# A change to a kernel

A Trainium2 kernel in Tile. Each change is traced through the code before it is run; then its result is given, and at the end why.

## The inputs

From the reference program:

~~~python
D_MODEL = 1024
BATCH = 1
SEQ = 256
DEPTH = 2
N_MIXERS = 4
HEAD_DIM = 64
N_HEADS_GROUP = D_MODEL // (N_MIXERS * HEAD_DIM)
GROUP_WIDTH = N_HEADS_GROUP * HEAD_DIM
MIX_WIDTH = N_MIXERS * GROUP_WIDTH
Q_BLK = 128
GRID_W = 64
NA_ROWS = 8
NA_COLS = 16
DIFF_QK_DIM = HEAD_DIM // 2
DIL_PATTERNS = ((128, 1), (512, 4), (2048, 16))
MLA_Q_RANK = D_MODEL // 4
MLA_KV_RANK = D_MODEL // 8
MLA_NOPE = HEAD_DIM
MLA_ROPE = HEAD_DIM // 2
MLA_V = HEAD_DIM
ROPE_THETA = 10000.0
T5_BUCKETS = 32
T5_MAX_DIST = 1024
T5_HEADS = 2 * N_HEADS_GROUP
D_FF = ((8 * D_MODEL + 3 * 256 - 1) // (3 * 256)) * 256
IN_WIDTH = 9 * GROUP_WIDTH + MLA_Q_RANK + MLA_KV_RANK + MLA_ROPE
EPS = 1e-6
SB_HEADS = D_MODEL // HEAD_DIM
SW_Q_HEADS = D_MODEL // HEAD_DIM
SW_KV_HEADS = max(1, SW_Q_HEADS // 8)
SW_GROUP = SW_Q_HEADS // SW_KV_HEADS
SW_IN = (SW_Q_HEADS + 2 * SW_KV_HEADS) * HEAD_DIM
WINDOW = 128
BLOCK = 128
ROPE_THETA_2 = 500000.0
ROT_DIM = HEAD_DIM // 4
N_MIXERS_2 = 2
def setup_inputs(seed=0):
    out = dict(first_inputs(seed))
    for name, value in second_inputs(seed + 1).items():
        if name != "x":
            out[name + "_2"] = value
    return out
def setup_inputs(seed=0):
    import zlib
    import numpy as np
    out = dict(_drawn_inputs(seed))
    spreads = {}
    factors = {'na_rpb': 3.742,
     'mla_q_norm': 8.0,
     'mla_kv_norm': 5.839,
     'norm_gains_2': 2.668,
     'sw_q_gain_2': 8.0,
     'sw_k_gain_2': 8.0,
     'sw_sinks_2': 125.171}
    for name, (base, spread) in spreads.items():
        noise = np.random.default_rng([zlib.crc32(name.encode()), seed]).standard_normal(out[name].shape)
        drawn = base * np.exp(spread * noise) if base else spread * noise
        out[name] = __import__('jax').numpy.asarray(drawn.astype(out[name].dtype))
    for name, factor in factors.items():
        out[name] = (out[name] * factor).astype(out[name].dtype)
    return out
~~~

## The kernel

This version passes the check below. Parts that the changes do not touch are left out, as marked.

~~~python
import math
from contextlib import ExitStack
import numpy as np
import concourse.bass as bass
import concourse.tile as tile
from concourse import mybir
from concourse._compat import with_exitstack
F32 = mybir.dt.float32
F32R = mybir.dt.float32r
BF16 = mybir.dt.bfloat16
I32 = mybir.dt.int32
AF = mybir.ActivationFunctionType
ALU = mybir.AluOpType
PSUM = bass.MemoryType.PSUM
D = 1024
S = 256
DEPTH = 2
NF = 22
DFF = NF * 128
# ... lines 20 to 39 stand in the diff
                for j in range(2):
                    add((tag, "v", j), name, idx, 4 * j, 4, vc, 256)
            else:
                c = qc if part == "q" else kc
                for j in range(2):
                    add((tag, part, j), name, idx, 0, 8, c + 128 * j, 128)
    for l in range(DEPTH):
        for j in range(4):
            add((("low", l), j), "w_in", (l,), 2 * j, 2, 2304, 416)
# ... lines 49 to 72 left out
C_ID = 0
C_NA = C_ID + 128
C_SW = C_NA + 64
C_NU = C_SW + 384
C_FL = C_NU + 128
# ... lines 78 to 84 left out
R_QG = 0
# ... lines 86 to 90 left out
R_SU = R_MK + 256
# ... lines 92 to 126 left out
def two_pi_parts():
    parts, rest = [], 2 * math.pi
    for _ in range(4):
        m, e = math.frexp(rest)
        part = math.ldexp(math.floor(m * 256), e - 8)
# ... lines 132 to 136 left out
def kernel_body(ctx: ExitStack, tc: tile.TileContext, x_in, wst, gains, rows, pos, rpb, t5, cst_in, out):
    nc = tc.nc
    PE, ACT, DVE, POOL = nc.tensor, nc.scalar, nc.vector, nc.gpsimd
    pc = ctx.enter_context(tc.tile_pool(name="const", bufs=1))
    wk = ctx.enter_context(tc.tile_pool(name="work", bufs=2))
    pp = ctx.enter_context(tc.tile_pool(name="psum", bufs=4, space=PSUM))
    units = weight_units()
    chunks = []
    at = 0
    slot = []
    for c0 in range(0, len(units), UNITS_PER_CHUNK):
        group = units[c0:c0 + UNITS_PER_CHUNK]
        o = 0
        for u in group:
            slot.append((len(chunks), o, u[4] * u[6]))
            o += u[4] * u[6]
        chunks.append((at, o))
        at += 128 * o
    index = {u[0]: n for n, u in enumerate(units)}
# ... lines 156 to 162 stand in the diff
        nc.sync.dma_start(out=t, in_=wst[off:off + 128 * n].rearrange("(p n) -> p n", p=128))
        raw[c] = t
    def split_piece(n):
        ch, o, w = slot[n]
        while done["load"] <= min(ch + RAW_BUFS - 1, len(chunks) - 1):
            load_chunk(done["load"])
            done["load"] += 1
        hi = wk.tile([128, w], F32R, name="wh", tag="wh", bufs=W_BUFS)
        lo = wk.tile([128, w], F32R, name="wl", tag="wl", bufs=W_BUFS)
        src = raw[ch][:, o:o + w]
        ACT.activation(out=hi, in_=src, func=AF.Copy)
        DVE.tensor_tensor(out=lo, in0=src, in1=hi.bitcast(F32), op=ALU.subtract)
        split[n] = (hi, lo)
        if n + 1 == len(slot) or slot[n + 1][0] != ch:
            del raw[ch]
    def ahead(n):
        while done["split"] <= min(n, len(units) - 1):
            split_piece(done["split"])
            done["split"] += 1
    def unit(key):
# ... lines 183 to 193 stand in the diff
    hh = pc.tile([128, 2, 8, 128], F32R, name="hh")
    hl = pc.tile([128, 2, 8, 128], F32R, name="hl")
    mhalf = pc.tile([128, 8], F32, name="mhalf")
    ident = cst[:, C_ID:C_ID + 128]
    flip = cst[:, C_FL:C_FL + 128]
# ... lines 199 to 205 left out
        return wk.tile([128, w], F32, name=name, tag=name, bufs=4)
    def gbank(name):
        return pp.tile([128, 512], F32, name=name, tag="g", bufs=4)
    def dbank(name):
        return pp.tile([128, 512], F32, name=name, tag="d", bufs=4)
    def bc(ap, shape):
        return ap.to_broadcast(shape)
    def rstd_of(v, w):
        y = small(8, "ry")
        POOL.tensor_tensor(out=y[:, :w], in0=v, in1=mhalf[:, :w], op=ALU.pow)
        t = small(8, "rt")
        DVE.tensor_tensor(out=t[:, :w], in0=y[:, :w], in1=y[:, :w], op=ALU.mult)
        DVE.tensor_tensor(out=t[:, :w], in0=t[:, :w], in1=v, op=ALU.mult)
        DVE.tensor_scalar(out=t[:, :w], in0=t[:, :w], scalar1=-0.5, scalar2=1.5, op0=ALU.mult, op1=ALU.add)
        z = small(8, "rz")
# ... lines 221 to 230 stand in the diff
            jk = wk.tile([128, 512], F32, name="junk", tag="t", bufs=3)
            ACT.activation(out=jk, in_=x[:, i, j * 512:(j + 1) * 512], func=AF.Square, accum_out=ss[:, j:j + 1])
        v = small(1, "sv")
# ... lines 234 to 253 stand in the diff
            DVE.tensor_tensor(out=x[:, i, sl], in0=ps, in1=x[:, i, sl], op=ALU.add)
        else:
            DVE.scalar_tensor_tensor(out=x[:, i, sl], in0=ps, scalar=scale, in1=x[:, i, sl], op0=ALU.mult, op1=ALU.add)
    def mm3(ps, lh, ll, rh, rl, first, last):
        PE.matmul(ps, lhsT=lh, rhs=rh, start=first, stop=False)
        PE.matmul(ps, lhsT=ll, rhs=rh, start=False, stop=False)
        PE.matmul(ps, lhsT=lh, rhs=rl, start=False, stop=last)
    def gemm_a(key, ps):
        wh, wl = unit(key)
        for k in range(8):
            sl = slice(k * 128, (k + 1) * 128)
            mm3(ps, wh[:, sl], wl[:, sl], hh[:, :, k, :], hl[:, :, k, :], k == 0, k == 7)
# ... lines 266 to 275 stand in the diff
                    k = u * nk + kk
                    sl = slice(kk * n, (kk + 1) * n)
# ... lines 278 to 295 stand in the diff
    def act_tiles():
        return (wk.tile([128, 256], F32R, name="ah", tag="ah", bufs=8),
                wk.tile([128, 256], F32R, name="al", tag="al", bufs=8))
# ... lines 299 to 331 stand in the diff
            if t < n:
                tasks[t][0]()
            fill()
            if 0 <= t - 1 < n:
                tasks[t - 1][1]()
            fill()
# ... lines 338 to 340 left out
    class Filler:
# ... lines 342 to 355 left out
        def until(self, mark):
            while mark not in self.seen:
                assert self.step(), mark
    def softmax_rows(ps, widths, t, mn, p, sm, bias, start=None):
        for b, (sl, bb) in enumerate(zip(widths, bias)):
            DVE.tensor_tensor_reduce(out=t[:, sl], in0=ps[:, sl], in1=bb, scale=-1.0,
                                     scalar=1e30 if start is None else start,
                                     op0=ALU.add, op1=ALU.min, accum_out=mn[:, b:b + 1])
            ACT.activation(out=p[:, sl], in_=t[:, sl], func=AF.Exp, scale=-1.0, bias=mn[:, b:b + 1],
                           accum_out=sm[:, b:b + 1])
    HALVES = (slice(0, 256), slice(256, 512))
# ... lines 367 to 389 stand in the diff
                for j in range(2):
                    yield from gemm_a((("mix", l, m), part, j), ps[:, j * 256:(j + 1) * 256])
                t = wk.tile([128, 2, 256], F32, name="qk", tag="qk", bufs=6)
                ACT.activation(out=t.rearrange("p a b -> p (a b)"), in_=ps, func=AF.Copy,
                               scale=scale if part == "q" else 1.0)
                store[m] = t
            ps = dbank("v")
            yield from gemm_b([(("mix", l, m), "v", j) for j in range(2)], [ps[:, 0:256], ps[:, 256:512]], 256, 4)
            t = wk.tile([128, 2, 256], F32, name="v", tag="v", bufs=3)
            ACT.activation(out=t.rearrange("p a b -> p (a b)"), in_=ps, func=AF.Copy)
            vt[m] = t
            yield ("qkv", m)
# ... lines 402 to 421 stand in the diff
            yield from qkv_fill(0, 0.125)
            yield from qkv_fill(2, 0.125)
            yield from out_fill()
        fill = Filler(all_fill())
        lows = [(("low", l), j) for j in range(4)]
# ... lines 427 to 429 left out
        def low(i):
            ps = dbank("low")
            for u, key in enumerate(lows):
                wh, wl = unit(key)
                for kk in range(2):
                    k = 2 * u + kk
                    sl = slice(kk * 416, (kk + 1) * 416)
# ... lines 437 to 443 stand in the diff
            ACT.activation(out=jk[:, 256:384], in_=ps[:, 256:384], func=AF.Square, accum_out=ss[:, 1:2])
            v = small(2, "sw")
            DVE.tensor_scalar(out=v[:, 0:1], in0=ss[:, 0:1], scalar1=1.0 / 256, scalar2=EPS, op0=ALU.mult, op1=ALU.add)
            DVE.tensor_scalar(out=v[:, 1:2], in0=ss[:, 1:2], scalar1=1.0 / 128, scalar2=EPS, op0=ALU.mult, op1=ALU.add)
            r = rstd_of(v, 2)
            c = wk.tile([128, 384], F32, name="cqn", tag="p", bufs=3)
            DVE.scalar_tensor_tensor(out=c[:, 0:256], in0=ps[:, 0:256], scalar=r[:, 0:1],
                                     in1=row[:, R_MQ + 256 * l:R_MQ + 256 * (l + 1)], op0=ALU.mult, op1=ALU.mult)
# ... lines 452 to 458 stand in the diff
                DVE.tensor_tensor(out=t[:, j], in0=src, in1=cs, op=ALU.mult)
            def four(ap):
                return ap.unsqueeze(1).to_broadcast([128, 4, 16])
            POOL.tensor_tensor(out=kc[:, :, 64:80], in0=four(t[:, 0, 0, :]), in1=four(t[:, 1, 1, :]), op=ALU.subtract)
            POOL.tensor_tensor(out=kc[:, :, 80:96], in0=four(t[:, 0, 1, :]), in1=four(t[:, 1, 0, :]), op=ALU.add)
            kcat.append(kc)
            return c
# ... lines 466 to 470 left out
        def up(i):
            ps = dbank("uq")
            wh, wl = unit((("uq", l), 0))
            for k in range(2):
                sl = slice(k * 384, (k + 1) * 384)
                mm3(ps[:, 0:384], cqh[:, i, k, :], cql[:, i, k, :], wh[:, sl], wl[:, sl], k == 0, k == 1)
            p2 = dbank("ukv")
            vh, vl = unit((("ukv", l), 0))
            mm3(p2, cqh[:, i, 2, :], cql[:, i, 2, :], vh, vl, True, True)
# ... lines 480 to 486 stand in the diff
            t = wk.tile([128, 2, 4, 2, 16], F32, name="rtq", tag="rtq", bufs=1)
            for j in range(2):
                cs = cst[:, C_RQ + 32 * i + 16 * j:C_RQ + 32 * i + 16 * j + 16]
                cs = cs.unsqueeze(1).unsqueeze(1).to_broadcast([128, 4, 2, 16])
                DVE.tensor_tensor(out=t[:, j], in0=q3[:, :, 64:96].rearrange("p h (a b) -> p h a b", a=2), in1=cs, op=ALU.mult)
            POOL.tensor_tensor(out=qc[:, :, 64:80], in0=t[:, 0, :, 0, :], in1=t[:, 1, :, 1, :], op=ALU.subtract)
            POOL.tensor_tensor(out=qc[:, :, 80:96], in0=t[:, 0, :, 1, :], in1=t[:, 1, :, 0, :], op=ALU.add)
# ... lines 494 to 496 left out
            qcat.append(qc)
        def cat_t(cat, store, hp):
            ps = gbank("tp")
            for h in range(2):
                for i in range(2):
                    o = (2 * h + i) * 128
                    PE.transpose(ps[0:96, o:o + 128], cat[i][:, 2 * hp + h, :], ident)
            t = wk.tile([128, 2, 256], F32, name="qk", tag="qk", bufs=6)
# ... lines 505 to 520 stand in the diff
            fill(1)
        vt[3] = v3
        state = {}
        def scores(m, h, c=None):
            ps = gbank("s")
            for i in range(2):
                if m == 3:
                    q, k, pr = qt[3, h // 2][:, h % 2], kt[3, h // 2][:, h % 2], slice(0, 96)
# ... lines 529 to 536 left out
            if m == 3:
                DVE.tensor_reduce(out=mn, in_=ps.rearrange("p (a b) -> p a b", a=2), axis=mybir.AxisListType.X, op=ALU.max)
                DVE.tensor_scalar(out=mn, in0=mn, scalar1=-1.0, scalar2=None, op0=ALU.mult)
                for i in range(2):
                    ACT.activation(out=p[:, HALVES[i]], in_=ps[:, HALVES[i]], func=AF.Exp, bias=mn[:, i:i + 1],
                                   accum_out=sm[:, i:i + 1])
            else:
# ... lines 544 to 550 stand in the diff
                softmax_rows(ps, HALVES, t, mn, p, sm, bias)
            DVE.reciprocal(out=rc, in_=sm)
            return p, rc
        def transposes(p, name):
            ps = gbank(name)
# ... lines 556 to 559 left out
            pt = wk.tile([128, 512], F32, name="pt", tag="pt", bufs=2)
            ACT.activation(out=pt, in_=ps, func=AF.Copy)
            return pt
        def plain_head(m, h):
# ... lines 564 to 573 left out
            def s3():
                pt = state.pop((m, h))
# ... lines 576 to 587 left out
        def diff_head(h):
# ... lines 589 to 602 left out
            def s3():
                pt = state.pop((1, h))
# ... lines 605 to 619 left out
                    on = wk.tile([128, 512], F32, name="on", tag="p", bufs=3)
# ... lines 621 to 641 left out
        last = plain_head(0, 1)
# ... lines 643 to 645 left out
            diff_out()
        tasks[-1] = (s1, s2, s3b)
# ... lines 648 to 658 stand in the diff
            gen = gemm_b(keys, [ps[:, 0:256], ps[:, 256:512]], 256, 4)
            yield next(gen)
            yield next(gen)
            if g == 0:
                yield "tile0"
            yield from gen
            t = wk.tile([128, 2, 256], F32, name="v", tag="v", bufs=3)
            ACT.activation(out=t.rearrange("p a b -> p (a b)"), in_=ps, func=AF.Copy)
            vt[g] = t
            for part, store in (("q", qt), ("k", kt)):
                ps = dbank(part)
                for j in range(2):
                    yield from gemm_a((("sb", g), part, j), ps[:, j * 256:(j + 1) * 256])
                t = wk.tile([128, 2, 256], F32, name="qk", tag="qk", bufs=6)
                ACT.activation(out=t.rearrange("p a b -> p (a b)"), in_=ps, func=AF.Copy,
                               scale=0.125 if part == "q" else 1.0)
# ... lines 675 to 690 stand in the diff
                yield from group(g)
# ... lines 692 to 699 stand in the diff
            o = (h % 2) * 64
            pr = slice(o, o + 64)
            def s1():
                fill.until(("qkv", g))
                q, k = qt[g][:, h // 2], kt[g][:, h // 2]
                ps = gbank("z")
                PE.matmul(ps[:, 0:384], lhsT=identb, rhs=maskb, start=True, stop=False)
                PE.matmul(ps[:, 0:256], lhsT=k[pr, 0:128], rhs=q[pr, :], start=False, stop=False)
# ... lines 708 to 724 left out
            def s3():
                w = state.pop(n)
                if h % 2 == 0:
                    state["o"] = gbank("o")
                ps = state["o"]
                PE.matmul(ps[pr, 0:256], lhsT=vt[g][:, 0, h * 64:(h + 1) * 64], rhs=w[:, 0:256], start=True, stop=False)
                PE.matmul(ps[pr, 128:256], lhsT=vt[g][:, 1, h * 64:(h + 1) * 64], rhs=w[:, 256:384], start=False, stop=True)
                if h % 2 == 1:
                    a = act_tiles()
                    hilo(ps[:, 0:256], *a)
                    mix[n // 2] = a
# ... lines 736 to 748 stand in the diff
            ACT.activation(out=sq, in_=ps, func=AF.Square)
            ss = small(8, "ss8")
            DVE.tensor_reduce(out=ss[:, 0:n], in_=sq.rearrange("p i h d -> p (i h) d"), axis=mybir.AxisListType.X, op=ALU.add)
            DVE.tensor_scalar(out=ss[:, 0:n], in0=ss[:, 0:n], scalar1=1.0 / 64, scalar2=EPS, op0=ALU.mult, op1=ALU.add)
            r = rstd_of(ss[:, 0:n], n)
            y = wk.tile([128, 2, heads, 64], F32, name="qn", tag="p", bufs=3)
            for i in range(2):
                DVE.tensor_tensor(out=y[:, i], in0=ps[:, i], in1=r[:, i * heads:(i + 1) * heads].unsqueeze(2).to_broadcast([128, heads, 64]), op=ALU.mult)
            y3 = y.rearrange("p i h d -> p (i h) d")
            POOL.tensor_tensor(out=y3, in0=y3, in1=row[:, gcol:gcol + 64].unsqueeze(1).to_broadcast([128, n, 64]), op=ALU.mult)
            for i in range(2):
                y16 = y[:, i, :, 0:16].rearrange("p h (a b) -> p h a b", a=2)
                t = wk.tile([128, 2, heads, 2, 8], F32, name="rts", tag="rtq", bufs=1)
                for j in range(2):
                    POOL.tensor_tensor(out=t[:, j], in0=y16, in1=rope[:, i, j].unsqueeze(1).unsqueeze(1).to_broadcast([128, heads, 2, 8]), op=ALU.mult)
                POOL.tensor_tensor(out=y[:, i, :, 0:8], in0=t[:, 0, :, 0, :], in1=t[:, 1, :, 1, :], op=ALU.subtract)
                POOL.tensor_tensor(out=y[:, i, :, 8:16], in0=t[:, 0, :, 1, :], in1=t[:, 1, :, 0, :], op=ALU.add)
            return y
        def transposed(y):
            ps = gbank("tp")
            for j in range(2):
                for i in range(2):
                    PE.transpose(ps[:, (j * 2 + i) * 128:(j * 2 + i + 1) * 128],
                                 y[:, i, 2 * j:2 * j + 2, :].rearrange("p h d -> p (h d)"), ident)
            t = wk.tile([128, 2, 256], F32, name="qk", tag="qk", bufs=6)
            ACT.activation(out=t.rearrange("p a b -> p (a b)"), in_=ps, func=AF.Copy)
            return t
        def kv_fill():
# ... lines 777 to 779 left out
            yield next(gen)
            yield "tile0"
            yield from gen
            ps3 = ps.rearrange("p (i c) -> p i c", i=2)
            v = wk.tile([128, 2, 128], F32, name="v", tag="v", bufs=3)
            ACT.activation(out=v, in_=ps3[:, :, 128:256], func=AF.Copy)
            vv.append(v)
            y = normed(ps3[:, :, 0:128].rearrange("p i (h d) -> p i h d", h=2), 2, R_KG, "k")
# ... lines 788 to 827 stand in the diff
            g, h = divmod(n, 4)
            o = (h % 2) * 64
# ... lines 830 to 836 stand in the diff
                PE.matmul(ps[:, 256:384], lhsT=q[pr, 0:128], rhs=k[pr, 0:128], start=True, stop=True)
                t = wk.tile([128, 384], F32, name="t", tag="t", bufs=3)
                p = wk.tile([128, 384], F32, name="p", tag="p", bufs=3)
                mn, sm, rc, es = small(2, "mn"), small(2, "sm"), small(2, "rc"), small(2, "es")
                softmax_rows(ps, WID, t, mn, p, sm, [cst[:, C_SW:C_SW + 256], cst[:, C_SW + 256:C_SW + 384]],
                             start=nsink[:, n:n + 1])
                ACT.activation(out=es, in_=mn, func=AF.Exp, bias=row[:, R_SI + n:R_SI + n + 1])
                DVE.tensor_tensor(out=sm, in0=sm, in1=es, op=ALU.add)
                DVE.reciprocal(out=rc, in_=sm)
# ... lines 846 to 851 stand in the diff
                for c, src in enumerate((256, 0, 128)):
                    PE.transpose(ps[:, c * 128:(c + 1) * 128], p[:, src:src + 128], ident)
                pt = wk.tile([128, 384], F32, name="pt", tag="pt", bufs=2)
                ACT.activation(out=pt, in_=ps[:, 0:384], func=AF.Copy)
                state[n] = pt
            def s3():
                pt = state.pop(n)
# ... lines 859 to 872 left out
    def toeplitz(dst, h0, add):
        for h in range(4):
            t = wk.tile([128, 384], F32, name="hank", tag="t", bufs=3)
            POOL.dma_start(out=t, in_=bass.AP(t5.tensor, t5.offset + (h0 + h) * 511, [[1, 128], [1, 384]]))
            ps = gbank("flip")
            PE.matmul(ps[:, 0:384], lhsT=flip, rhs=t, start=True, stop=True)
            if add is None:
                ACT.activation(out=dst[:, h], in_=ps[:, 0:384], func=AF.Copy)
            else:
# ... lines 882 to 892 stand in the diff
        extra = []
        for c in (C_LC, C_SB):
            t = wk.tile([128, 384], F32, name="extra", tag="p", bufs=3)
            POOL.dma_start(out=t, in_=cst_in[:, c:c + 384])
            extra.append(t)
        toeplitz(bias_d, 0, None)
        toeplitz(bias_c, 4, extra[0])
        DVE.tensor_copy(out=maskb, in_=extra[1])
        DVE.tensor_copy(out=identb, in_=ident)
        DVE.tensor_scalar(out=nsink, in0=row[:, R_SI:R_SI + 16], scalar1=-1.0, scalar2=None, op0=ALU.mult)
        DVE.tensor_scalar(out=row[:, R_QG:R_QG + 64], in0=row[:, R_QG:R_QG + 64], scalar1=0.125, scalar2=None, op0=ALU.mult)
        for l in range(DEPTH):
            li = 0.8 - 0.6 * math.exp(-0.3 * l)
            v = row[:, R_LA + 128 * l:R_LA + 128 * (l + 1)].rearrange("p (a b d) -> p a b d", a=2, b=2)
            pr = pc.tile([128, 2, 32], F32, name=f"lp{l}")
            DVE.tensor_tensor(out=pr, in0=v[:, :, 0, :], in1=v[:, :, 1, :], op=ALU.mult)
            s2 = pc.tile([128, 2], F32, name=f"ls{l}")
            DVE.tensor_reduce(out=s2, in_=pr, axis=mybir.AxisListType.X, op=ALU.add)
            ACT.activation(out=s2, in_=s2, func=AF.Exp)
            DVE.tensor_tensor(out=lam[:, l:l + 1], in0=s2[:, 0:1], in1=s2[:, 1:2], op=ALU.subtract)
            DVE.tensor_scalar(out=lam[:, l:l + 1], in0=lam[:, l:l + 1], scalar1=li, scalar2=None, op0=ALU.add)
            sl = slice(R_SU + 64 * l, R_SU + 64 * (l + 1))
            DVE.tensor_scalar(out=row[:, sl], in0=row[:, sl], scalar1=1.0 - li, scalar2=None, op0=ALU.mult)
        pf = pc.tile([128, 2], F32, name="pf")
        DVE.tensor_copy(out=pf, in_=pi)
        ang = pc.tile([128, 2, 8], F32, name="ang")
        m = pc.tile([128, 2, 8], F32, name="angm")
        for i in range(2):
            DVE.tensor_scalar(out=ang[:, i], in0=cst[:, C_IF:C_IF + 8], scalar1=pf[:, i:i + 1], scalar2=None, op0=ALU.mult)
        magic = 1.5 * 2.0 ** 23
        for j, shift in ((0, 0.25), (1, 0.0)):
            DVE.tensor_scalar(out=m, in0=ang, scalar1=1.0 / (2 * math.pi), scalar2=shift, op0=ALU.mult, op1=ALU.add)
            DVE.tensor_scalar(out=m, in0=m, scalar1=magic, scalar2=None, op0=ALU.add)
            DVE.tensor_scalar(out=m, in0=m, scalar1=-magic, scalar2=-shift, op0=ALU.add, op1=ALU.add)
            a = pc.tile([128, 2, 8], F32, name=f"red{j}")
            for n, part in enumerate(two_pi_parts()):
                DVE.scalar_tensor_tensor(out=a, in0=m, scalar=-part, in1=ang if n == 0 else a, op0=ALU.mult, op1=ALU.add)
# ... lines 930 to 962 stand in the diff
    us = weight_units()
    for c0 in range(0, len(us), UNITS_PER_CHUNK):
        cols = []
        for _, name, idx, k0, nk, c, n in us[c0:c0 + UNITS_PER_CHUNK]:
            w = a[name][idx][k0 * 128:(k0 + nk) * 128, c:c + n]
            cols.append(w.reshape(nk, 128, n).transpose(1, 0, 2).reshape(128, nk * n))
        parts.append(np.concatenate(cols, axis=1).reshape(-1))
    gains = np.concatenate([
# ... lines 971 to 985 left out
def kernel(**inputs):
# ... lines 987 to 991 left out
    arrays, args = {}, []
    for name, v in layout(inputs).items():
        arrays[f"in_{name}_dram"] = v
        args.append(nc.dram_tensor(f"in_{name}_dram", v.shape, _mybir.dt.from_np(v.dtype), kind="ExternalInput").ap())
    for i, (shape, dtype) in enumerate(_OUTS):
        dt = _mybir.dt.from_np(np.dtype(dtype))
        args.append(nc.dram_tensor(f"out_{i}_dram", shape, dt, kind="ExternalOutput").ap())
# ... lines 999 to 1002 left out
~~~

## The check

Each version is built for the chip and then run in the instruction-level simulator with its race detector on. The run must end, and the outputs must be finite and agree with the reference within bounds. A version can fail by a data race, a semaphore race, a deadlock, NaN or inf, wrong values, a read of memory that it has not written, or a refusal by the build. The simulator fills memory that was never written with NaN and refuses most reads of bytes that still belong to an earlier tile. Tile gives a tile its slot at its first write; tiles of one tag take their slots in the order in which the code first writes them, while other ready work may be reordered; a deadlock over slots is found when the kernel is built. The race detector takes semaphore waits and drains, with what follows from them, as order. Queue order serves between TensorE's matmuls and transposes, except in the row-tile case below; on another engine it does not order a compute instruction's write after an earlier compute instruction's read, whatever the distance. It also counts as data races, when nothing orders them, two engines on one PSUM bank and 32-partition quadrant, reads included; two matmuls from different row tiles of one tiling mode into one bank and quadrant; and two Pool instructions in which different Q7 cores both read or both write the same 16 partitions, the cores being counted from each operand's start partition. A wait on an engine's compute instruction covers its earlier compute instructions. Most reads of SBUF or PSUM bytes last written under another tensor's name are refused, padding included.

## Change 1, to the kernel above

~~~diff
--- before.py
+++ after.py
@@ -20,20 +20,26 @@
 EPS = 1e-6
 NEG = -1e30
 STAGES = 99
-UNITS_PER_CHUNK = 3
+UNITS_PER_CHUNK = 2
 def weight_units():
     units = []
     def add(key, name, idx, k0, nk, c0, nc):
         units.append((key, name, idx, k0, nk, c0, nc))
     def ffn(tag, gate, up, down):
-        def gu(f):
+        def dn(f):
+            add((tag, "d", f), down[0], down[1], f, 1, 0, D)
+        for part, (name, idx, c) in (("g", gate), ("u", up)):
+            for j in range(2):
+                add((tag, part, "head", j), name, idx, 4 * j, 4, c, 256)
+        for f in range(2, NF):
             add((tag, "g", f), gate[0], gate[1], 0, 8, gate[2] + f * 128, 128)
+            if f == 3:
+                dn(0)
             add((tag, "u", f), up[0], up[1], 0, 8, up[2] + f * 128, 128)
-        gu(0)
-        for f in range(NF):
-            if f + 1 < NF:
-                gu(f + 1)
-            add((tag, "d", f), down[0], down[1], f, 1, 0, D)
+            if f >= 3:
+                dn(f - 2)
+        dn(NF - 2)
+        dn(NF - 1)
     def qkv(tag, name, idx, qc, kc, vc, first):
         for part in first:
             if part == "v":
@@ -156,7 +162,7 @@
     raw = {}
     split = {}
     done = {"load": 0, "split": 0}
-    RAW_BUFS, W_BUFS, AHEAD = 3, 6, 3
+    RAW_BUFS, W_BUFS, LIVE = 3, 7, 6
     def load_chunk(c):
         off, n = chunks[c]
         t = wk.tile([128, n], F32, name="raw", tag="raw", bufs=RAW_BUFS)
@@ -183,11 +189,10 @@
         n = index[key]
         ahead(n)
         return split[n]
-    def used(key):
-        n = index[key]
-        ahead(n + AHEAD)
     def free(key):
         del split[index[key]]
+        while len(split) < LIVE and done["split"] < len(units):
+            ahead(done["split"])
     cst = pc.tile([128, C_END], F32, name="cst")
     row = pc.tile([128, R_END], F32, name="row")
     x = pc.tile([128, 2, D], F32, name="x")
@@ -221,10 +226,13 @@
         DVE.tensor_tensor(out=z[:, :w], in0=y[:, :w], in1=t[:, :w], op=ALU.mult)
         return z[:, :w]
     gain_t = {}
-    def load_gain(n):
-        t = wk.tile([128, D], F32, name="gb", tag="gb", bufs=1)
-        POOL.dma_start(out=t, in_=gains[n:n + 1, :].broadcast_to([128, D]))
-        gain_t[n] = t
+    gain_n = [0]
+    def gains_to(n):
+        while gain_n[0] <= min(n, 10):
+            t = wk.tile([128, D], F32, name="gb", tag="gb", bufs=2)
+            POOL.dma_start(out=t, in_=gains[gain_n[0]:gain_n[0] + 1, :].broadcast_to([128, D]))
+            gain_t[gain_n[0]] = t
+            gain_n[0] += 1
     def x_rstd(i):
         ss = small(2, "ss")
         for j in range(2):
@@ -234,20 +242,40 @@
         DVE.tensor_tensor(out=v, in0=ss[:, 0:1], in1=ss[:, 1:2], op=ALU.add)
         DVE.tensor_scalar(out=v, in0=v, scalar1=1.0 / D, scalar2=EPS, op0=ALU.mult, op1=ALU.add)
         return rstd_of(v, 1)
-    def norm_tile(n, i):
+    xns = {}
+    def norm_pre(n, i):
         r = x_rstd(i)
-        g = gain_t[n]
         for j in range(2):
             xn = wk.tile([128, 512], F32, name="xn", tag="p", bufs=3)
             sl = slice(j * 512, (j + 1) * 512)
-            DVE.scalar_tensor_tensor(out=xn, in0=x[:, i, sl], scalar=r, in1=g[:, sl], op0=ALU.mult, op1=ALU.mult)
+            DVE.scalar_tensor_tensor(out=xn, in0=x[:, i, sl], scalar=r, in1=gain_t[n][:, sl], op0=ALU.mult, op1=ALU.mult)
+            xns[i, j] = xn
+        if i == 1:
+            del gain_t[n]
+            gains_to(n + 2)
+    def norm_post(i):
+        for j in range(2):
+            xn = xns.pop((i, j))
             ps = gbank("tp")
             for k in range(4):
                 PE.transpose(ps[:, k * 128:(k + 1) * 128], xn[:, k * 128:(k + 1) * 128], ident)
-            hv = hh[:, i, 4 * j:4 * j + 4, :].rearrange("p k t -> p (k t)")
-            lv = hl[:, i, 4 * j:4 * j + 4, :].rearrange("p k t -> p (k t)")
-            ACT.activation(out=hv, in_=ps, func=AF.Copy)
-            DVE.tensor_tensor(out=lv, in0=ps, in1=hv.bitcast(F32), op=ALU.subtract)
+            hilo(ps, hh[:, i, 4 * j:4 * j + 4, :].rearrange("p k t -> p (k t)"),
+                 hl[:, i, 4 * j:4 * j + 4, :].rearrange("p k t -> p (k t)"))
+    def finish(i, banks, scale, nxt):
+        for j in range(2):
+            residual(i, j, banks[i][j], scale)
+        if nxt == 4:
+            r = x_rstd(i)
+            for j in range(2):
+                sl = slice(j * 512, (j + 1) * 512)
+                DVE.scalar_tensor_tensor(out=x[:, i, sl], in0=x[:, i, sl], scalar=r, in1=gain_t[4][:, sl], op0=ALU.mult, op1=ALU.mult)
+            nxt = 5
+        if nxt is not None:
+            norm_pre(nxt, i)
+        else:
+            for j in range(2):
+                sl = slice(j * 512, (j + 1) * 512)
+                nc.sync.dma_start(out=out[0, i * 128:(i + 1) * 128, sl], in_=x[:, i, sl])
     def residual(i, j, ps, scale=None):
         sl = slice(j * 512, (j + 1) * 512)
         if scale is None:
@@ -266,10 +294,9 @@
             if k == 3:
                 yield
         free(key)
-        used(key)
         yield
-    def gemm_b(keys, outs, n, nk):
-        for i in range(2):
+    def gemm_b(keys, outs, n, nk, tiles=(0, 1)):
+        for i in tiles:
             for u, key in enumerate(keys):
                 wh, wl = unit(key)
                 for kk in range(nk):
@@ -278,18 +305,36 @@
                     mm3(outs[i], hh[:, i, k, :], hl[:, i, k, :], wh[:, sl], wl[:, sl], k == 0, k == 7)
                 if i == 1:
                     free(key)
-                    used(key)
                 yield
-    def rows_product(key, ah, al, banks, tiles=(0, 1), last_use=True, first=False, last=False):
+    def rows_product(key, ah, al, banks, tiles=(0, 1), first=False, last=False):
         wh, wl = unit(key)
         for i in tiles:
             tk = slice(i * 128, (i + 1) * 128)
             for j in range(2):
                 sl = slice(j * 512, (j + 1) * 512)
                 mm3(banks[i][j], ah[:, tk], al[:, tk], wh[:, sl], wl[:, sl], first, last)
-        if last_use:
+        if 1 in tiles:
             free(key)
-            used(key)
+    def rows_steps(keys, acts, scale, nxt):
+        banks = [[dbank("o") for _ in range(2)] for _ in range(2)]
+        n = len(keys)
+        for c in range(n - 3):
+            while acts(c) is None:
+                yield
+            for i in range(2):
+                rows_product(keys[c], *acts(c), banks, (i,), first=c == 0)
+                yield
+        for i in range(2):
+            for c in range(n - 3, n):
+                while acts(c) is None:
+                    yield
+                rows_product(keys[c], *acts(c), banks, (i,), last=c == n - 1)
+                yield
+            if i == 0:
+                finish(0, banks, scale, nxt)
+        if nxt is not None:
+            norm_post(0)
+        finish(1, banks, scale, nxt)
     def hilo(src, hi, lo):
         ACT.activation(out=hi, in_=src, func=AF.Copy)
         DVE.tensor_tensor(out=lo, in0=src, in1=hi.bitcast(F32), op=ALU.subtract)
@@ -299,33 +344,48 @@
     def drain(gen):
         for _ in gen:
             pass
-    def ffn(tag, gain, scale):
+    def ffn(tag, scale, nxt):
+        acts = {}
+        heads = [gbank("gu") for _ in range(2)]
         for i in range(2):
-            norm_tile(gain, i)
-        if gain + 1 < 11:
-            load_gain(gain + 1)
-        banks = [[dbank("d") for _ in range(2)] for _ in range(2)]
-        acts = {}
-        def down(f, tiles, last_use):
-            rows_product((tag, "d", f), *acts[f], banks, tiles, last_use, first=f == 0, last=f == NF - 1)
-            if last_use:
-                del acts[f]
-        for f in range(NF):
+            for part, c in (("g", 0), ("u", 256)):
+                drain(gemm_b([(tag, part, "head", j) for j in range(2)], {i: heads[i][:, c:c + 256]}, 256, 4, (i,)))
+            if i == 0:
+                norm_post(1)
+        sgs = []
+        for i in range(2):
+            sg = wk.tile([128, 256], F32, name="sg", tag="sg", bufs=2)
+            ACT.activation(out=sg, in_=heads[i][:, 0:256], func=AF.Silu)
+            DVE.tensor_tensor(out=sg, in0=heads[i][:, 256:512], in1=sg, op=ALU.mult)
+            sgs.append(sg)
+        order = [(tag, "d", f) for f in range(NF)]
+        down = rows_steps(order, lambda c: acts.get(c), scale, nxt)
+        def steps(n):
+            for _ in range(n):
+                next(down, None)
+        for f in range(2, NF):
             ps = gbank("gu")
             drain(gemm_a((tag, "g", f), ps[:, 0:256]))
+            if f == 2:
+                pt = gbank("aT")
+                for i in range(2):
+                    for g in range(2):
+                        PE.transpose(pt[:, g * 256 + i * 128:g * 256 + (i + 1) * 128], sgs[i][:, g * 128:(g + 1) * 128], ident)
+                for g in range(2):
+                    acts[g] = act_tiles()
+                    hilo(pt[:, g * 256:(g + 1) * 256], *acts[g])
+            if f == 3:
+                steps(2)
             drain(gemm_a((tag, "u", f), ps[:, 256:512]))
             sg = wk.tile([128, 256], F32, name="sg", tag="sg", bufs=2)
             ACT.activation(out=sg, in_=ps[:, 0:256], func=AF.Silu)
             DVE.tensor_tensor(out=sg, in0=ps[:, 256:512], in1=sg, op=ALU.mult)
             acts[f] = act_tiles()
             hilo(sg, *acts[f])
-            if 1 <= f < NF - 1:
-                down(f - 1, (0, 1), True)
-        down(NF - 2, (0, 1), True)
-        for i in range(2):
-            down(NF - 1, (i,), i == 1)
-            for j in range(2):
-                residual(i, j, banks[i][j], scale)
+            if 3 <= f < NF - 1:
+                steps(2)
+                acts.pop(f - 4, None)
+        drain(down)
     def pipeline(tasks, fill, after=None):
         n = len(tasks)
         for t in range(n + 2):
@@ -367,23 +427,29 @@
     def transposed_p(p, n):
         ps = gbank("pT")
         return ps
-    def first_attention(l, gain):
+    def first_attention(l, nxt):
         marks = {}
         vt, qt, kt = {}, {}, {}
         mix = {k: None for k in range(8)}
-        banks = []
-        na = wk.tile([128, 4, 6, 64], F32, name="na", tag="na", bufs=1)
-        for h in range(4):
-            t = wk.tile([128, 6, 64], F32, name="hank", tag="t", bufs=3)
+        na = []
+        hank = []
+        for hp in range(2):
+            t = wk.tile([128, 2, 6, 64], F32, name="hank", tag="wh", bufs=W_BUFS)
             for rl in range(2):
-                POOL.dma_start(out=t[(1 - rl) * 64:(2 - rl) * 64],
-                               in_=bass.AP(rpb.tensor, rpb.offset + ((l * 4 + h) * 15 + 5 - rl) * 127,
-                                           [[1, 64], [127, 6], [1, 64]]))
-            ps = gbank("flip")
-            PE.matmul(ps[:, 0:384], lhsT=flip, rhs=t.rearrange("p a b -> p (a b)"), start=True, stop=True)
-            DVE.tensor_tensor(out=na[:, h], in0=ps[:, 0:384].rearrange("p (a b) -> p a b", a=6),
-                              in1=cst[:, C_NA:C_NA + 64].unsqueeze(1).to_broadcast([128, 6, 64]), op=ALU.add)
-        norm_tile(gain, 0)
+                for h in range(2):
+                    POOL.dma_start(out=t[(1 - rl) * 64:(2 - rl) * 64, h],
+                                   in_=bass.AP(rpb.tensor, rpb.offset + ((l * 4 + 2 * hp + h) * 15 + 5 - rl) * 127,
+                                               [[1, 64], [127, 6], [1, 64]]))
+            hank.append(t)
+        def na_bias():
+            for hp in range(2):
+                t = wk.tile([128, 2, 6, 64], F32, name="na", tag="na", bufs=2)
+                for h in range(2):
+                    ps = gbank("flip")
+                    PE.matmul(ps[:, 0:384], lhsT=flip, rhs=hank[hp][:, h].rearrange("p a b -> p (a b)"), start=True, stop=True)
+                    DVE.tensor_tensor(out=t[:, h], in0=ps[:, 0:384].rearrange("p (a b) -> p a b", a=6),
+                                      in1=cst[:, C_NA:C_NA + 64].unsqueeze(1).to_broadcast([128, 6, 64]), op=ALU.add)
+                na.append(t)
         def qkv_fill(m, scale):
             for part, store in (("q", qt), ("k", kt)):
                 ps = dbank(part)
@@ -402,20 +468,8 @@
         def out_fill():
             while mix[2] is None:
                 yield
-            banks.extend([[dbank("o") for _ in range(2)] for _ in range(2)])
-            for n, k in enumerate((6, 7, 2, 3, 0, 1, 4, 5)):
-                while mix[k] is None:
-                    yield
-                if n < 7:
-                    for i in range(2):
-                        rows_product((("wo", l), k), *mix[k], banks, (i,), i == 1, first=n == 0)
-                        yield
-                else:
-                    for i in range(2):
-                        rows_product((("wo", l), k), *mix[k], banks, (i,), i == 1, first=False, last=True)
-                        for j in range(2):
-                            residual(i, j, banks[i][j])
-                        yield
+            order = (6, 7, 2, 3, 0, 1, 4, 5)
+            yield from rows_steps([(("wo", l), k) for k in order], lambda c: mix[order[c]], None, nxt)
             yield "out"
         def all_fill():
             yield from qkv_fill(1, 32.0 ** -0.5)
@@ -437,7 +491,6 @@
                     mm3(ps[:, 0:416], hh[:, i, k, :], hl[:, i, k, :], wh[:, sl], wl[:, sl], k == 0, k == 7)
                 if i == 1:
                     free(key)
-                    used(key)
             ss = small(2, "ss")
             jk = wk.tile([128, 512], F32, name="junk", tag="t", bufs=3)
             ACT.activation(out=jk[:, 0:256], in_=ps[:, 0:256], func=AF.Square, accum_out=ss[:, 0:1])
@@ -452,7 +505,7 @@
             DVE.scalar_tensor_tensor(out=c[:, 256:384], in0=ps[:, 256:384], scalar=r[:, 1:2],
                                      in1=row[:, R_MK + 128 * l:R_MK + 128 * (l + 1)], op0=ALU.mult, op1=ALU.mult)
             kc = wk.tile([128, 4, 96], F32, name="kcat", tag="cat", bufs=4)
-            t = wk.tile([128, 2, 2, 16], F32, name="rt", tag="rt2", bufs=2)
+            t = wk.tile([128, 2, 2, 16], F32, name="rt", tag="rt2", bufs=1)
             src = ps[:, 384:416].rearrange("p (a b) -> p a b", a=2)
             for j in range(2):
                 cs = cst[:, C_RK + 32 * i + 16 * j:C_RK + 32 * i + 16 * j + 16].unsqueeze(1).to_broadcast([128, 2, 16])
@@ -480,7 +533,6 @@
             if i == 1:
                 free((("uq", l), 0))
                 free((("ukv", l), 0))
-                used((("ukv", l), 0))
             q3 = ps[:, 0:384].rearrange("p (h d) -> p h d", h=4)
             qc = wk.tile([128, 4, 96], F32, name="qcat", tag="cat", bufs=4)
             ACT.activation(out=qc[:, :, 0:64], in_=q3[:, :, 0:64], func=AF.Copy, scale=96.0 ** -0.5)
@@ -505,16 +557,18 @@
             ACT.activation(out=t[0:96].rearrange("p a b -> p (a b)"), in_=ps[0:96, :], func=AF.Copy)
             store[3, hp] = t
         c0 = low(0)
-        norm_tile(gain, 1)
-        load_gain(gain + 1)
+        norm_post(1)
+        c1 = low(1)
         low_t(0, c0)
-        c1 = low(1)
         fill(2)
         up(0)
         low_t(1, c1)
         fill(2)
         up(1)
+        if l == 0:
+            prepare_more()
         fill(3)
+        na_bias()
         for hp in range(2):
             cat_t(qcat, qt, hp)
             cat_t(kcat, kt, hp)
@@ -544,7 +598,7 @@
                 t = wk.tile([128, 512], F32, name="t", tag="t", bufs=3)
                 if m == 0:
                     ps4 = ps.rearrange("p (i a b) -> p i a b", i=2, a=4)
-                    bias = [na[:, h, 2 - 2 * i:6 - 2 * i].rearrange("p a b -> p (a b)") for i in range(2)]
+                    bias = [na[h // 2][:, h % 2, 2 - 2 * i:6 - 2 * i].rearrange("p a b -> p (a b)") for i in range(2)]
                 else:
                     bt = bias_d if m == 1 else bias_c
                     bias = [bt[:, h, 128 - 128 * i:384 - 128 * i] for i in range(2)]
@@ -648,11 +702,10 @@
         tasks += [plain_head(0, h) for h in range(2, 4)] + [plain_head(2, h) for h in range(4)]
         pipeline(tasks, fill)
         fill.until("out")
-    def stick(gain):
+    def stick(nxt):
         vt, qt, kt = {}, {}, {}
         mix = [None] * 8
-        banks = []
-        norm_tile(gain, 0)
+        ACT.preload_act_table_set("natural_log_exp_and_others")
         def group(g):
             ps = dbank("v")
             keys = [(("sb", g), "v", j) for j in range(2)]
@@ -675,16 +728,7 @@
                 store[g] = t
             yield ("qkv", g)
         def out_fill():
-            banks.extend([[dbank("o") for _ in range(2)] for _ in range(2)])
-            for k in range(8):
-                while mix[k] is None:
-                    yield
-                for i in range(2):
-                    rows_product((("sbo",), k), *mix[k], banks, (i,), i == 1, first=k == 0, last=k == 7)
-                    if k == 7:
-                        for j in range(2):
-                            residual(i, j, banks[i][j])
-                    yield
+            yield from rows_steps([(("sbo",), k) for k in range(8)], lambda c: mix[c], None, nxt)
             yield "out"
         def all_fill():
             for g in range(4):
@@ -692,8 +736,7 @@
             yield from out_fill()
         fill = Filler(all_fill())
         fill.until("tile0")
-        norm_tile(gain, 1)
-        load_gain(gain + 1)
+        norm_post(1)
         state = {}
         def head(n):
             g, h = divmod(n, 4)
@@ -736,13 +779,11 @@
             return s1, s2, s3
         pipeline([head(n) for n in range(16)], fill)
         fill.until("out")
-    def window(gain):
-        qT = {}
+    def window(nxt):
+        qT, qn = {}, {}
         mix = [None] * 8
-        banks = []
         kT = []
         vv = []
-        norm_tile(gain, 0)
         def normed(ps, heads, gcol, name):
             n = 2 * heads
             sq = wk.tile([128, 2, heads, 64], F32, name="sq", tag="t", bufs=3)
@@ -788,40 +829,32 @@
             k4 = wk.tile([128, 2, 4, 64], F32, name="k4", tag="p", bufs=3)
             POOL.tensor_copy(out=k4.rearrange("p i (h c) d -> p (i h) c d", c=2),
                              in_=y.rearrange("p i h d -> p (i h) d").unsqueeze(2).to_broadcast([128, 4, 2, 64]))
-            yield
-            yield
-            kT.append(transposed(k4))
-            yield
+            kT.append(k4)
         def q_fill(g):
             ps = dbank("q")
             yield from gemm_b([(("sw", g), j) for j in range(2)], [ps[:, 0:256], ps[:, 256:512]], 256, 4)
-            y = normed(ps.rearrange("p (i h d) -> p i h d", i=2, h=4), 4, R_QG, "q")
-            return y
+            qn[g] = normed(ps.rearrange("p (i h d) -> p i h d", i=2, h=4), 4, R_QG, "q")
+            yield ("q", g)
         def out_fill():
-            banks.extend([[dbank("o") for _ in range(2)] for _ in range(2)])
-            for k in range(8):
-                while mix[k] is None:
-                    yield
-                for i in range(2):
-                    rows_product((("swo",), k), *mix[k], banks, (i,), i == 1, first=k == 0, last=k == 7)
-                    if k == 7:
-                        for j in range(2):
-                            residual(i, j, banks[i][j])
-                    yield
+            yield
+            yield
+            yield from rows_steps([(("swo",), k) for k in range(8)], lambda c: mix[c], None, nxt)
             yield "out"
         def all_fill():
             yield from kv_fill()
             for g in range(4):
-                y = yield from q_fill(g)
-                yield
-                yield
-                qT[g] = transposed(y)
-                yield ("q", g)
+                yield from q_fill(g)
             yield from out_fill()
+        def q_ready(g):
+            if g < 4 and g not in qT:
+                fill.until(("q", g))
+                qT[g] = transposed(qn.pop(g))
         fill = Filler(all_fill())
         fill.until("tile0")
-        norm_tile(gain, 1)
-        load_gain(gain + 1)
+        norm_post(1)
+        fill.until(("q", 1))
+        kT[0] = transposed(kT[0])
+        q_ready(0)
         state = {}
         WID = (slice(0, 256), slice(256, 384))
         def head(n):
@@ -830,7 +863,7 @@
             pr = slice(o, o + 64)
             kv = n // 8
             def s1():
-                fill.until(("q", g))
+                q_ready(g)
                 q, k = qT[g][:, h // 2], kT[0][:, kv]
                 ps = gbank("s")
                 PE.matmul(ps[:, 0:256], lhsT=q[pr, 128:256], rhs=k[pr, :], start=True, stop=True)
@@ -846,6 +879,8 @@
                 for b in range(2):
                     DVE.tensor_scalar(out=p[:, WID[b]], in0=p[:, WID[b]], scalar1=rc[:, b:b + 1], scalar2=None, op0=ALU.mult)
                 state[n] = p
+                if h == 3:
+                    q_ready(g + 1)
             def s2():
                 p = state[n]
                 ps = gbank("pT")
@@ -882,11 +917,15 @@
                 DVE.tensor_tensor(out=dst[:, h], in0=ps[:, 0:384], in1=add, op=ALU.add)
     def prepare():
         DVE.memset(mhalf, -0.5)
-        for i in range(2):
-            ACT.dma_start(out=x[:, i], in_=x_in[0, i * 128:(i + 1) * 128, :])
+        nc.sync.dma_start(out=x[:, 0], in_=x_in[0, 0:128, :])
+        ACT.dma_start(out=x[:, 1], in_=x_in[0, 128:256, :])
+        gains_to(1)
         ACT.dma_start(out=cst, in_=cst_in[:, 0:C_END])
-        load_gain(0)
         POOL.dma_start(out=row, in_=rows.broadcast_to([128, R_END]))
+        ahead(3)
+        norm_pre(0, 0)
+        norm_post(0)
+        norm_pre(0, 1)
     def prepare_more():
         pi = pc.tile([128, 2], I32, name="pi")
         POOL.dma_start(out=pi, in_=pos)
@@ -930,33 +969,20 @@
             pi32 = float(np.nextafter(np.float32(math.pi), np.float32(0)))
             DVE.tensor_scalar(out=a, in0=a, scalar1=pi32, scalar2=-pi32, op0=ALU.min, op1=ALU.max)
             ACT.activation(out=rope[:, :, j], in_=a, func=AF.Sin)
-    def final_norm(n):
-        for i in range(2):
-            r = x_rstd(i)
-            for j in range(2):
-                sl = slice(j * 512, (j + 1) * 512)
-                DVE.scalar_tensor_tensor(out=x[:, i, sl], in0=x[:, i, sl], scalar=r, in1=gain_t[n][:, sl], op0=ALU.mult, op1=ALU.mult)
-        load_gain(n + 1)
     with tc.manual_schedule():
         prepare()
-        ahead(2)
-        prepare_more()
         stages = []
         for l in range(DEPTH):
-            stages.append(lambda l=l: first_attention(l, 2 * l))
-            stages.append(lambda l=l: ffn(("ffn", l), 2 * l + 1, None))
-        stages.append(lambda: final_norm(4))
-        stages.append(lambda: ffn(("ffn2", 0, 0), 5, 0.5))
-        stages.append(lambda: stick(6))
-        stages.append(lambda: ffn(("ffn2", 0, 1), 7, 0.5))
-        stages.append(lambda: ffn(("ffn2", 1, 0), 8, 0.5))
-        stages.append(lambda: window(9))
-        stages.append(lambda: ffn(("ffn2", 1, 1), 10, 0.5))
-        for s in stages[:STAGES]:
-            s()
-        for i in range(2):
-            for j in range(2):
-                nc.sync.dma_start(out=out[0, i * 128:(i + 1) * 128, j * 512:(j + 1) * 512], in_=x[:, i, j * 512:(j + 1) * 512])
+            stages.append((first_attention, (l,), 2 * l + 1))
+            stages.append((ffn, (("ffn", l), None), 2 * l + 2))
+        stages.append((ffn, (("ffn2", 0, 0), 0.5), 6))
+        stages.append((stick, (), 7))
+        stages.append((ffn, (("ffn2", 0, 1), 0.5), 8))
+        stages.append((ffn, (("ffn2", 1, 0), 0.5), 9))
+        stages.append((window, (), 10))
+        stages.append((ffn, (("ffn2", 1, 1), 0.5), None))
+        for n, (f, args, nxt) in enumerate(stages[:STAGES]):
+            f(*args, nxt if n + 1 < STAGES else None)
 def layout(inputs):
     a = {k: np.asarray(v) for k, v in inputs.items()}
     parts = []
~~~

### Trace

1. Hunks in order.
- `UNITS_PER_CHUNK` 3→2 and the ffn unit order: raw chunks, weight order.
- `RAW_BUFS, W_BUFS, LIVE = 3, 7, 6`: tags "wh" and "wl" go from 6 to 7. `used` is gone and `free` now refills the splits.
- Gains: `gains_to`, tag "gb" with 2 buffers.
- `norm_tile` becomes `norm_pre`, `norm_post` and `finish`.
- `gemm_b` gets `tiles`; `rows_steps` is new.
- ffn: two head columns computed token-major, down projection through a generator.
- first_attention: two "hank" tiles under tag "wh", `na_bias`, `prepare_more` after `up(1)`, "rt2" 2→1.
- stick and window: `norm_post(1)`, table preload, `qn`, later transposes.
- prepare, final norm and stage list.

2. Space. A "wh" tile holds at most 1024 fp32 per partition, 4096 B. One more hi and one more lo add 8192 B. Raw chunks shrink from 3×1024 to 2×1024 columns, three buffers: minus 12288 B. "gb" adds 4096 B. The sum is 0. "na" goes from one tile of 6144 B to two of 3072 B, also 0, and "rt2" shrinks. Space is no concern.

3. Gains. The start loads 0 and 1; `norm_pre(0, 1)` deletes 0 and loads 2. After n=3, `gains_to(5)` gives 4 and 5 in two slots. `finish` with nxt 4 reads `gain_t[4]` for each i, then `norm_pre(5, i)`. Only at i=1 does `gains_to(7)` load 6 and 7, after the last read of 4 in the code. Each gain has a writer before its reader.

4. Head columns of the ffn. `heads[i][:, 0:256]` gets eight k steps over two keys, the first with start=True. Then the u group starts in the same bank. The Trainium skill's PSUM page says the first matmul's flag clears bits for the whole bank but leaves data. The g group is complete by then, so its sums stay. The keys are freed only at i=1. `norm_post(1)` stands between the i=0 and i=1 passes, so hh tile 1 is written before it is read.

5. `rows_steps` in the ffn, n=22. At f=3 `steps(2)` before u does c=0; acts[0] comes from f=2. The end of f=3 does c=1. f=4 does c=2 with acts[2] and pops 0. f=20 does c=18, the last of `range(19)`. The tail runs 19, 20, 21 for i=0 and then i=1, holding three weights. Acts 17..21 are still present. First and last flags fall on c=0 and c=21. This works.

6. Window. `kT[0] = transposed(kT[0])` comes after ("q",1). Tag "p" then holds k4, qn[0] and qn[1], three of three, and the k result was read by the Pool copy. Later qn[2] and qn[3] can be held beside one softmax p; the next p then waits for `s2`'s transposes, which need no later ACT work than the earlier p. How many steps the Filler takes is in lines left out, so this place stays slightly open.

7. Weight slots with the new hank tiles. The lines are `t = wk.tile([128, 2, 6, 64], F32, name="hank", tag="wh", bufs=W_BUFS)` for hp in 0, 1, and `while len(split) < LIVE and done["split"] < len(units): ahead(done["split"])`. Both hank tiles stay live until the flip matmuls of `na_bias`, which stands after `fill(3)`. Seven slots minus two leave five for weights, while LIVE asks for six. Can the sixth write always find a slot in time?

8. First layer. `ahead(3)` splits w0..w3, and hank0 and hank1 follow: six slots. In low(1) the free of the first low key leaves three, so three pieces are split. The first takes the seventh slot, the next takes the slot just freed, and the third has to wait for the next low key. Its hi write is an ACT copy. PE goes on with low(1)'s next key, which needs hh and the key already split, so it frees a slot. That wait resolves under per-engine order.

9. After the fourth low key is freed, six pieces are live over five slots. The sixth hi copy waits for the next weight that PE finishes. On PE come `low_t(0, c0)`, whose input was made earlier, then `fill(2)`: gemm_a yields at k==3 and at its end, so one unit is finished. This also resolves. The free there creates the next blocked copy, resolved by the next finished unit: through `up(0)`, `low_t(1, c1)`, `fill(2)`. Their inputs (cqh, c1) come from ACT work placed before the blocked copy.

10. `up(1)` at i=1 executes `free((("uq", l), 0))` and `free((("ukv", l), 0))`. Each brings len(split) back to 6. The first copy can use a slot freed in `up(1)`. After the second, again six pieces sit over five slots. So the last hi copy on ACT, called X, waits for the next weight release on PE. The exact unit number depends on omitted lines; the count does not.

11. What does PE do next? For l == 0 the new line `prepare_more()` stands between `up(1)` and `fill(3)`. It calls `toeplitz(bias_d, 0, None)`, four flips with `ps = gbank("flip")`, evacuated by `ACT.activation(out=dst[:, h], in_=ps[:, 0:384], func=AF.Copy)`. Then `toeplitz(bias_c, 4, extra[0])` makes four more. Tag "g" has four banks. The fifth flip at the latest needs a bank that an ACT copy of bias_d has read out.

12. That ACT copy stands behind X in ACT's in-order queue; the Trainium skill's PSUM page calls ScalarE's queue strict FIFO. X waits for a "wh" slot. The next weight read on PE is in `fill(3)`, behind the eight flips, and the hank releases in `na_bias` are later still. PE's matmuls start and complete in program order, by the TensorE page. The cycle: X → weight release in fill(3) → flip 5 on PE → ACT copy of flip 1 → X.

13. Could reordering dissolve it? The body is under `tc.manual_schedule()`, which reads as code order per engine, though its definition is not shown. A scheduler that let the bias_d copies pass X would avoid the cycle. A stricter one, which needs the release before the write in code order, would already stop at step 8. In layer 1 the stage starts with six live weights plus two hanks, eight tiles on seven slots, so the shortage returns there, without prepare_more.

14. Could another slot be free at X? The seven are hank0, hank1 and five live weights. No other "wh" tile exists, and no free remains before `fill(3)`. The suspicion holds.

15. Weighing. Values, gains, PSUM flags and space look consistent. The one fault found is the over-committed "wh" tag, eight live tiles on seven slots, with flips between the blocked copy and its release. The forecast is a slot deadlock found at the build; the remaining doubt is how freely the scheduler may move ready ACT work past a blocked write.

Verdict before the run: it deadlocks (chance of passing: 27 in 100).

### Result

The version deadlocked.

~~~text
DeadlockException: Deadlock detected!
Tile wh_431 (needed by I-433, InstActivation from kernel.py::179) is waiting for a slot of tag 'wh' (without tag= or offset=, a tile's tag is its name) of pool 'work' (bufs=7); all of that tag's slots are held by hank_168, hank_173, wh_285, wh_295, wh_356, wh_410, wh_427.
Tile raw_565 (needed by I-566, InstDMACopy from kernel.py::169) is waiting for a slot of tag 'raw' (without tag= or offset=, a tile's tag is its name) of pool 'work' (bufs=3); all of that tag's slots are held by raw_283, raw_354, raw_425.
If the tiles on a line above must be live at the same time, raise bufs= for their tag or give some of them another tag.
  line 1025, in kernel: with _tile.TileContext(nc) as tc:
~~~

## Trying a fix

Steps 7 to 12 found it: `wh_431` is X, and `hank_168`, `hank_173` and five weights hold `bufs=7`; `raw_565` waits as a consequence. The repair must fit both hanks beside the weights in both layers: `LIVE` 5 makes 5 + 2 = 7 without more space.

~~~diff
--- before.py
+++ after.py
@@ -163,5 +163,5 @@
     split = {}
     done = {"load": 0, "split": 0}
-    RAW_BUFS, W_BUFS, LIVE = 3, 7, 6
+    RAW_BUFS, W_BUFS, LIVE = 3, 7, 5
     def load_chunk(c):
         off, n = chunks[c]
~~~

In layer 0 the four early weights grow to five only after frees; layer 1 starts with five, so both hank tiles find slots. The low projection and the ffn heads hold four keys and the `rows_steps` tail three, so five suffice, and no space is added. Open risks are a left-out unit order that forces more splits, and the "p" slots of `window`, which this early deadlock may have hidden. Chance of passing: 70 in 100.

The patched version passed the check.

The run confirms that five weight pieces beside the hank tiles leave no deadlock and that `window` passes. Layer 1's shortage was never run separately, nor was the patched version on a chip. The patch cures the fault. It gives up the sixth look-ahead piece everywhere, though the hanks share "wh" only until `na_bias()`; another place to mend is the hank tiles' `tag="wh"`.

## Why change 1 failed

The deciding rule is the check's text's, that a tile takes its slot at its first write and tiles of one tag are first written in code order, together with the code order per engine under `tc.manual_schedule()`, which here keeps the bias_d copies on ACT behind the blocked write. Before the change these lines were protected because each hank tile stood under tag "t" and was flipped in the same loop pass, ahead of any later weight, while "wh" held weights alone.

On a chip. The build stops while the instructions are being ordered, so no program exists and nothing reaches a chip.

The trace in hindsight. The forecast was right. Steps 10 to 12 and 14 decided it, and they hold: the seven holders that step 14 counts are exactly those that the message lists. Steps 9 and 10 rested on left-out lines of `low_t` and `Filler`, and step 6 on the Filler's pace. Step 13's doubt is settled in part: the build got past the earlier shortages of step 8 and stopped at a later one. Its layer 1 shortage was not run on its own, and in the patched version `LIVE` = 5 leaves room there for both hank tiles. Step 6's window question is answered by the patched version, which keeps that code and passes.

To carry over. When a change lends a rotating tag's slots to another tile or raises a look-ahead target, add all the tiles that can be live together against `bufs`. Then check what each in-order engine must run between the blocked write and the next release.
